# A change to a kernel

A Trainium2 kernel in Tile for eight cores. Each change is traced through the code before it is run; then its result is given, and at the end why.

## The inputs

From the reference program:

~~~python
D_MODEL = 1024
BATCH = 1
SEQ = 512
DEPTH = 1
CHUNK = 64
ATT_HEADS = 8
ATT_KV_HEADS = 2
HEAD_DIM = 64
WINDOW = 128
WIN_CHUNKS = WINDOW // CHUNK
ATT_WIDTH = ATT_HEADS * HEAD_DIM
KV_WIDTH = ATT_KV_HEADS * HEAD_DIM
SSD_INNER = D_MODEL
SSD_HEAD_DIM = 64
SSD_HEADS = SSD_INNER // SSD_HEAD_DIM
SSD_GROUPS = 2
SSD_STATE = 64
CONV_WIDTH = 4
SSD_CONV_DIM = SSD_INNER + 2 * SSD_GROUPS * SSD_STATE
DT_MIN = 0.001
DT_MAX = 0.1
N_EXPERT_GROUPS = 4
EXPERTS_PER_GROUP = 8
N_EXPERTS = N_EXPERT_GROUPS * EXPERTS_PER_GROUP
TOP_K_INNER = 2
D_FF_EXPERT = 256
PLE_DIM = 256
LN_EPS = 1e-5
RMS_EPS = 1e-5
DN_ALPHA = (2 * DEPTH) ** 0.25
DN_BETA = (8 * DEPTH) ** -0.25
NEG_INF = -1e30
IN_PROJ_DIM = ATT_WIDTH + 2 * KV_WIDTH + SSD_INNER + SSD_CONV_DIM + SSD_HEADS + 2 * D_MODEL
kernel_name = 'hybrid_swa_ssd_hmoe_deepnorm'
~~~

The reference program's inputs, by name, type and shape, before any split over the cores:

~~~text
x: bfloat16 [1, 512, 1024]
p: bfloat16 [1, 1, 512, 256]
ln0_w: bfloat16 [1024]
ln0_b: bfloat16 [1024]
w_in: bfloat16 [1, 1024, 5136]
b_gate: bfloat16 [1, 2, 1024]
conv_w: bfloat16 [1, 4, 1280]
conv_b: bfloat16 [1, 1280]
dt_bias: bfloat16 [1, 16]
a_log: bfloat16 [1, 16]
d_skip: bfloat16 [1, 16]
ssd_norm_w: bfloat16 [1, 1024]
sinks: bfloat16 [1, 8]
w_out_attn: bfloat16 [1, 512, 1024]
w_out_ssd: bfloat16 [1, 1024, 1024]
w_out: bfloat16 [1, 1024, 1024]
ln1_w: bfloat16 [1, 1024]
ln1_b: bfloat16 [1, 1024]
w_router_group: bfloat16 [1, 1024, 4]
b_router_group: bfloat16 [1, 4]
w_router_expert: bfloat16 [1, 1024, 32]
b_router_expert: bfloat16 [1, 32]
w_exp_gate: bfloat16 [1, 4, 8, 1024, 256]
w_exp_up: bfloat16 [1, 4, 8, 1024, 256]
w_exp_down: bfloat16 [1, 4, 8, 256, 1024]
w_ple: bfloat16 [1, 256, 1024]
w_ple_gate: bfloat16 [1, 1024, 1024]
b_ple_gate: bfloat16 [1, 1024]
ln2_w: bfloat16 [1, 1024]
ln2_b: bfloat16 [1, 1024]
~~~

## The kernel

This version passes the check below.

~~~python
import numpy as np
import ml_dtypes
from concourse import mybir
import concourse.bass as bass
BF = mybir.dt.bfloat16
F32 = mybir.dt.float32
AF = mybir.ActivationFunctionType
OP = mybir.AluOpType
AX = mybir.AxisListType
C8 = ("core_a", "core_b", "hbm")
GROUPS = [list(range(8))]
ALPHA = 2.0 ** 0.25
NEG = -1e30
CAP = 64
CAP2 = 32
PIECES = {(0, 1): 2, (0, 3): 2, (1, 1): 2, (1, 2): 1, (1, 3): 1}
def input_shard_spec():
    exp = (None, ("core_a", "core_b"), "hbm", None, None)
    return {
        "p": (None, None, C8, None),
        "b_gate": (None, None, C8),
        "dt_bias": (None, C8),
        "a_log": (None, C8),
        "d_skip": (None, C8),
        "sinks": (None, C8),
        "w_exp_gate": exp,
        "w_exp_up": exp,
        "w_exp_down": exp,
    }
def _consts():
    i = np.arange(128)
    ident = np.eye(128, dtype=np.float32)
    ustrict = (i[:, None] < i[None, :]).astype(np.float32)
    uincl = (i[:, None] <= i[None, :]).astype(np.float32)
    ones = np.ones((128, 384), np.float32)
    iota = np.broadcast_to(np.arange(CAP, dtype=np.float32), (128, CAP))
    maskneg = np.where(i[None, :] >= i[:, None], 0.0, NEG).astype(np.float32)
    sel = np.zeros((128, 4, 64), np.float32)
    for p in range(128):
        for b in range(4):
            sel[p, b, 4 * (p % 16) + b] = 1.0
    cb = np.concatenate([ident, uincl, ones, maskneg, ustrict, iota, sel.reshape(128, 256)], axis=1).astype(ml_dtypes.bfloat16)
    cf = np.concatenate([ident, np.roll(ident, 64, axis=1)], axis=1).astype(np.float32)
    q = np.arange(128)[:, None]
    j = np.arange(256)[None, :]
    dist = np.abs(128 + q - j).astype(np.float32)
    rel = j // 64 - q // 64
    valid = (rel == 1) | (rel == 2)
    ab = np.stack([np.where(valid, -(2.0 ** -(h + 1)) * dist, NEG) for h in range(8)]).astype(np.float32)
    par = np.stack([np.broadcast_to(np.array([1.0 - h % 2, h % 2], np.float32), (128, 2)) for h in range(8)])
    ab = np.concatenate([ab, par], axis=2).astype(np.float32)
    return cb, cf, ab
def kernel(tc, ins, outs):
    E = mybir.EngineType
    with tc.manual_schedule(engines={E.Activation, E.PE, E.DVE, E.SP}):
        _body(tc, ins, outs)
def _body(tc, ins, outs):
    nc = tc.nc
    pid = nc.partition_id()
    grp = nc.snap(pid // 4) if hasattr(nc, "snap") else pid // 4
    cb_np, cf_np, ab_np = _consts()
    cb_d = nc.inline_tensor(cb_np, name="c_bf")
    cf_d = nc.inline_tensor(cf_np, name="c_f32")
    ab_d = nc.inline_tensor(ab_np, name="c_ab")
    wpool_cm = tc.tile_pool(name="w", bufs=1)
    p1_cm = tc.tile_pool(name="ps1", bufs=1, space=bass.MemoryType.PSUM)
    pp_cm = tc.tile_pool(name="ps", bufs=7, space=bass.MemoryType.PSUM)
    with wpool_cm as W, pp_cm as PP, p1_cm as P1:
        def ps(name, shape=(128, 512), dt=F32):
            return PP.tile(list(shape), dt, tag="ps", name=name)
        def ps1(name, shape=(128, 512), dt=F32):
            return P1.tile(list(shape), dt, tag="ps1", name=name)
        share = {"rowx": "xx", "s3x": "wo", "r3x": "ws", "xsl": "pe", "sgx": "thx", "ax": "thb", "r2": "hT", "s3": "wp", "r3": "wa", "r4": "ws", "wed": "xx", "PTx": "pTs", "axT": "dg", "h2": "wg", "Pm": "MM", "PT": "LL", "xg": "sc",
                 "ysl": "rowm", "gs": "pe", "h1f": "pTs", "sg": "ho", "h1p": "dg", "sq": "qT", "yn": "kT",
                 "att": "xsT", "yw": "xdt", "s4": "sz", "pre": "thx", "s2": "thb", "h1b": "thz", "act": "Bt", "h1": "Gb", "ga": "rowm", "ex": "d1x",
                 "pu": "Ct", "h1c": "rsB", "gsc": "xp", "sgm": "zs"}
        def sb(name, shape, dt=BF):
            return W.tile(list(shape), dt, name=name, tag="t_" + share.get(name, name))
        xx = sb("xx", [128, 2, 4, 1024])
        x, xn = xx[:, 0], xx[:, 1]
        xv = ins["x"][0].rearrange("(b p) d -> p b d", p=128)
        cb = sb("cb", [128, cb_np.shape[1]])
        cf = sb("cf", [128, cf_np.shape[1]], F32)
        va = sb("va", [16, 128])
        vr = sb("vr", [34, 128])
        cbr = sb("cbr", [1, 256])
        srow = sb("srow", [1, 8])
        sd, ad, gd = nc.sync.dma_start, nc.scalar.dma_start, nc.gpsimd.dma_start
        rowv = lambda ap, k: ap.rearrange("(k p) -> k p", k=k)
        cw = ins["conv_w"][0]
        cbv = ins["conv_b"][0]
        ad(out=x[:, 0, :], in_=xv[:, 0, :])
        sd(out=cb[:, 0:128], in_=cb_d[:, 0:128])
        sd(out=x[:, 1, :], in_=xv[:, 1, :])
        ad(out=x[:, 2, :], in_=xv[:, 2, :])
        sd(out=va[0:8, :], in_=rowv(ins["ln0_w"][:], 8))
        sd(out=va[8:16, :], in_=rowv(ins["ln0_b"][:], 8))
        sd(out=x[:, 3, :], in_=xv[:, 3, :])
        nc.scalar.preload_act_table_set("natural_log_exp_and_others")
        sd(out=cb[:, 128:768], in_=cb_d[:, 128:768])
        sd(out=vr[0:4, :], in_=cw[:, bass.ds(pid * 128, 128)])
        sd(out=vr[4:8, :].rearrange("j (u c) -> j u c", u=2), in_=cw[:, 1024:1280].rearrange("j (u g c) -> j u g c", u=2, g=2)[:, :, bass.ds(grp, 1), :].squeeze(2))
        sd(out=srow[:, 0:2], in_=ins["dt_bias"][:, :])
        sd(out=srow[:, 2:4], in_=ins["a_log"][:, :])
        sd(out=srow[:, 4:6], in_=ins["d_skip"][:, :])
        sd(out=srow[:, 6:7], in_=ins["sinks"][:, :])
        sd(out=vr[8:10, :], in_=ins["b_gate"][0])
        sd(out=vr[10:18, :], in_=rowv(ins["ssd_norm_w"][0], 8))
        sd(out=vr[18:26, :], in_=rowv(ins["ln1_w"][0], 8))
        sd(out=vr[26:34, :], in_=rowv(ins["ln1_b"][0], 8))
        sd(out=cbr[:, 0:128], in_=cbv[bass.ds(pid * 128, 128)].unsqueeze(0))
        sd(out=cbr[:, 128:256].rearrange("o (u c) -> o u c", u=2), in_=cbv[1024:1280].rearrange("(o u g c) -> o u g c", o=1, u=2, g=2)[:, :, bass.ds(grp, 1), :].squeeze(2))
        ident, uincl, ones_b = (cb[:, 128 * j:128 * (j + 1)] for j in range(3))
        ux = cb[:, 128:640]
        maskneg, ustr = cb[:, 640:768], cb[:, 768:896]
        iota = cb[:, 896:896 + CAP]
        sel = cb[:, 896 + CAP:896 + CAP + 256].rearrange("p (b t) -> p b t", b=4)
        identf, swapf = (cf[:, 128 * j:128 * (j + 1)] for j in range(2))
        wi = ins["w_in"][0].rearrange("(k p) c -> p k c", p=128)
        wp = sb("wp", [128, 4, 8, 128])
        wx, wbc, wqk, wz = (wp[:, j] for j in range(4))
        wvd = sb("wvd", [128, 8, 66])
        wg = sb("wg", [128, 2, 8, 128])
        gd(out=wqk[:, :, 0:64], in_=wi[:, :, bass.ds(pid * 64, 64)])
        gd(out=wqk[:, :, 64:128], in_=wi[:, :, bass.ds(grp * 64 + 512, 64)])
        gd(out=wvd[:, :, 64:66], in_=wi[:, :, bass.ds(pid * 2 + 3072, 2)])
        gd(out=wvd[:, :, 0:64], in_=wi[:, :, bass.ds(grp * 64 + 640, 64)])
        gd(out=wx, in_=wi[:, :, bass.ds(pid * 128 + 1792, 128)])
        for u in range(2):
            gd(out=wbc[:, :, 64 * u:64 * u + 64], in_=wi[:, :, bass.ds(grp * 64 + 2816 + 128 * u, 64)])
        ab = sb("ab", [128, 258], F32)
        sd(out=ab[:], in_=ab_d[bass.ds(pid, 1)].squeeze(0))
        sd(out=cf[:], in_=cf_d[:, :])
        sd(out=cb[:, 768:], in_=cb_d[:, 768:])
        flight = []
        def big(out, in_, depth=3, after=None):
            i = nc.sync.dma_start(out=out, in_=in_)
            for j in ([flight[-depth]] if len(flight) >= depth else []) + ([after] if after is not None else []):
                tc.add_manual_dep(i.ins, j.ins.name, mybir.DependencyInfo(mybir.DependencyClass.Sync, mybir.DependencyReason.DATA), reason="bounded prefetch")
            flight.append(i)
        big(wz, wi[:, :, bass.ds(pid * 128 + 768, 128)])
        for j in range(2):
            big(wg[:, j], wi[:, :, bass.ds(pid * 128 + 3088 + 1024 * j, 128)])
        wa = sb("wa", [128, 4, 1024])
        big(wa[:], ins["w_out_attn"][0].rearrange("(r p) c -> p r c", p=128))
        ws = sb("ws", [128, 8, 1024])
        wsv = ins["w_out_ssd"][0].rearrange("(r p) c -> p r c", p=128)
        for j in range(4):
            big(ws[:, 2 * j:2 * j + 2], wsv[:, 2 * j:2 * j + 2])
        wo = sb("wo", [128, 8, 1024])
        wov = ins["w_out"][0].rearrange("(r p) c -> p r c", p=128)
        for j in range(4):
            big(wo[:, 2 * j:2 * j + 2], wov[:, 2 * j:2 * j + 2])
        xo = sb("xo", [128, 512])
        for c in range(2):
            cs = slice(512 * c, 512 * c + 512)
            hs = slice(64 * c, 64 * c + 64)
            gd(out=xo[hs, :], in_=ins["x"][0][bass.ds(pid * 64, 64), cs])
        wrb = sb("wrb", [128, 8, 36])
        gd(out=wrb[:, :, 0:4], in_=ins["w_router_group"][0].rearrange("(k p) c -> p k c", p=128))
        gd(out=wrb[:, :, 4:36], in_=ins["w_router_expert"][0].rearrange("(k p) c -> p k c", p=128))
        rb = sb("rb", [1, 36])
        gd(out=rb[:, 0:4], in_=ins["b_router_group"][:, :])
        gd(out=rb[:, 4:36], in_=ins["b_router_expert"][:, :])
        brow = sb("brow", [1, 1024])
        gd(out=brow[:], in_=ins["b_ple_gate"][0:1, :])
        po = sb("po", [64, 256])
        gd(out=po[:], in_=ins["p"][0, 0])
        names = ("ln0_w", "ln0_b", "ln1_w", "ln1_b", "ln2_w", "ln2_b")
        rows = {nm: sb("row_" + nm, [128, 512]) for nm in names[2:]}
        rowx = sb("rowx", [1, 4, 1024])
        rowz = sb("rowz", [1, 2, 1024])
        def load_rows():
            for j, nm in enumerate(names):
                gd(out=rowx[:, j, :] if j < 4 else rowz[:, j - 4, :], in_=ins[nm][:].unsqueeze(0) if j < 2 else ins[nm][0:1, :])
        cn = sb("cn", [128, 8], F32)
        nc.vector.memset(cn[:, 0:1], 1e-5)
        nc.vector.memset(cn[:, 1:2], -0.5)
        one5 = sb("one5", [128, 512])
        nc.vector.memset(one5[:], 1.0)
        xp = sb("xp", [128, 2, 516])
        nc.vector.memset(xp[:, :, 0:3], 0.0)
        def warm(name, n, pool=ps1):
            pw_ = pool("warm" + name)
            for _ in range(n):
                nc.tensor.matmul(pw_[:], one5[:, 0:128], one5[:], start=True, stop=True)
        def spread(j, pool, n=0):
            pr_ = pool("prow_%d" % j)
            for _ in range(n):
                nc.tensor.matmul(pr_[:], one5[:, 0:128], one5[:], start=True, stop=True)
            for c in range(2):
                nc.tensor.matmul(pr_[64 * c:64 * c + 64, :], ones_b[0:1, 0:64], (rowx[:, j] if j < 4 else rowz[:, j - 4])[:, 512 * c:512 * c + 512], start=True, stop=True, skip_group_check=True)
            return pr_
        def rstd_act(var_ap, out_ap, scale=1.0):
            nc.scalar.activation(out_ap, var_ap, AF.Ln, scale=scale, bias=cn[0:out_ap.shape[0], 0:1])
            nc.scalar.activation(out_ap, out_ap, AF.Exp, scale=-0.5)
        st0 = sb("st0", [128, 4, 2, 6], F32)
        mv0 = sb("mv0", [128, 4, 2], F32)
        rs0 = sb("rs0", [128, 4], F32)
        sa0 = sb("sa0", [128, 2], F32)
        hT = sb("hT", [128, 8, 512])
        vf = sb("vf", [128, 56], F32)
        def stats0(b):
            for c in range(2):
                nc.vector.bn_stats(st0[:, b, c, :], x[:, b, 512 * c:512 * c + 512])
            nc.vector.bn_aggr(mv0[:, b, :], st0[:, b].rearrange("p a c -> p (a c)"))
        warm("0", 13)
        pT = [ps("pT%d" % u, [128, 2, 512], BF) for u in range(4)]
        pva = ps1("pva", [128, 50], BF)
        def norm0(b):
            nc.vector.tensor_scalar(xn[:, b, :], x[:, b, :], mv0[:, b, 0:1], rs0[:, b:b + 1], OP.subtract, OP.mult)
        def trans0(b):
            for k in range(8):
                nc.tensor.transpose(pT[k // 2][:, k % 2, 128 * b:128 * b + 128], xn[:, b, 128 * k:128 * k + 128], ident)
        stats0(0)
        rstd_act(mv0[:, 0, 1:2], rs0[:, 0:1])
        nc.scalar.activation(xn[:, 2, :], x[:, 2, :], AF.Identity, accum_out=sa0[:, 0:1])
        stats0(1)
        norm0(0)
        rstd_act(mv0[:, 1, 1:2], rs0[:, 1:2])
        nc.scalar.activation(xn[:, 2, :], x[:, 2, :], AF.Square, accum_out=sa0[:, 1:2])
        nc.tensor.transpose(pva[:, 0:16], va[:], ident[0:16, 0:16])
        trans0(0)
        warm("a", 7, ps)
        stats0(3)
        nc.vector.tensor_copy(vf[:, 0:16], pva[:, 0:16])
        rstd_act(mv0[:, 3, 1:2], rs0[:, 3:4])
        nc.vector.tensor_scalar(mv0[:, 2, :], sa0[:], 1.0 / 1024, None, OP.mult)
        nc.vector.scalar_tensor_tensor(sa0[:, 0:1], mv0[:, 2, 0:1], mv0[:, 2, 0:1], mv0[:, 2, 1:2], OP.mult, OP.subtract)
        nc.vector.tensor_scalar(mv0[:, 2, 1:2], sa0[:, 0:1], -1.0, 0.0, OP.mult, OP.max)
        rstd_act(mv0[:, 2, 1:2], rs0[:, 2:3])
        norm0(1)
        trans0(1)
        norm0(3)
        trans0(3)
        norm0(2)
        trans0(2)
        warm("1", 9, ps)
        for k in range(8):
            src = pT[k // 2][:, k % 2, :]
            if k in (0, 1, 6):
                nc.scalar.activation(hT[:, k, :], src, AF.Identity, scale=vf[:, k:k + 1], bias=vf[:, 8 + k:9 + k])
            else:
                nc.vector.tensor_scalar(hT[:, k, :], src, vf[:, k:k + 1], vf[:, 8 + k:9 + k], OP.mult, OP.add)
        load_rows()
        nc.tensor.transpose(pva[:, 16:50], vr[:], ident[0:34, 0:34])
        nc.vector.tensor_copy(vf[:, 16:50], pva[:, 16:50])
        vfb = sb("vfb", [128, 16])
        nc.vector.tensor_copy(vfb[:], pva[:, 34:50])
        dg = sb("dg", [128, 2, 4, 128])
        for c in range(2):
            for j in range(4):
                nc.gpsimd.tensor_scalar(dg[:, c, j, :], ident, vf[:, 16 + 4 * c + j:17 + 4 * c + j], None, OP.mult)
        psr = ps1("psr", [128, 7])
        nc.tensor.matmul(psr[:], ones_b[0:1, :], srow[:, 0:7], start=True, stop=True)
        sv = sb("sv", [128, 8], F32)
        nc.vector.tensor_copy(sv[:, 0:2], psr[:, 0:2])
        nc.scalar.activation(sv[:, 2:4], psr[:, 2:4], AF.Exp)
        for h in range(2):
            nc.vector.tensor_scalar(sv[64 * h:64 * h + 64, 4:5], psr[64 * h:64 * h + 64, 4 + h:5 + h], 0.25, None, OP.mult)
        nc.vector.tensor_copy(sv[:, 6:7], psr[:, 6:7])
        def proj(name, w):
            pt = ps(name)
            for k in range(8):
                nc.tensor.matmul(pt[:], w[:, k, :], hT[:, k, :], start=(k == 0), stop=(k == 7))
            return pt
        pvd = ps("pvd", [128, 4, 66])
        for b in range(4):
            for k in range(8):
                nc.tensor.matmul(pvd[:, b, :], hT[:, k, 128 * b:128 * b + 128], wvd[:, k, :], start=(k == 0), stop=(k == 7))
        pqk = proj("pqk", wqk)
        d1 = sb("d1", [128, 4, 2], F32)
        d2 = sb("d2", [128, 4, 2], F32)
        d3 = sb("d3", [128, 4, 2], F32)
        dtt = sb("dtt", [128, 4, 2], F32)
        dts = sb("dts", [128, 4, 2], F32)
        dA = sb("dA", [128, 4, 2], F32)
        dAb = sb("dAb", [128, 2, 4, 2])
        nc.vector.tensor_tensor(d1[:], pvd[:, :, 64:66], sv[:, 0:2].unsqueeze(1).to_broadcast([128, 4, 2]), OP.add)
        nc.scalar.activation(d2[:], d1[:], AF.Abs)
        nc.scalar.activation(d3[:], d2[:], AF.Exp, scale=-1.0)
        nc.scalar.activation(d2[:], d3[:], AF.Ln, bias=1.0)
        nc.scalar.preload_act_table_set("exp_and_others")
        v = sb("v", [128, 4, 2, 64])
        for u in range(2):
            nc.vector.tensor_scalar(v[:, :, u, :], pvd[:, :, 0:64], ab[:, 256 + u:257 + u], None, OP.mult)
        nc.vector.scalar_tensor_tensor(dtt[:], d1[:], 0.0, d2[:], OP.max, OP.add)
        nc.vector.scalar_tensor_tensor(dA[:], dtt[:], -1.0, sv[:, 2:4].unsqueeze(1).to_broadcast([128, 4, 2]), OP.mult, OP.mult)
        nc.vector.tensor_copy(dAb[:, 0], dA[:])
        nc.vector.tensor_tensor(dAb[:, 1], dA[:], dAb[:, 0], OP.subtract)
        qT = sb("qT", [64, 512])
        kT = sb("kT", [64, 512])
        nc.scalar.activation(qT[:], pqk[0:64, :], AF.Copy)
        nc.vector.tensor_copy(kT[:], pqk[64:128, :])
        px = proj("px", wx)
        nc.scalar.activation(xp[:, 0, 3:515], px[:], AF.Copy)
        pac = ps1("pac", [128, 4, 2])
        for i in range(2):
            nc.tensor.matmul(pac[:], uincl, dAb[:, i], start=(i == 0), stop=False, skip_group_check=True)
        for c in range(3):
            for i in range(2):
                nc.tensor.matmul(pac[:, c + 1:4, :], ones_b, dAb[:, i, c:c + 1, :].to_broadcast([128, 3 - c, 2]), start=False, stop=(c == 2 and i == 1), skip_group_check=True)
        nac = sb("nac", [128, 4, 2], F32)
        nc.vector.tensor_scalar(nac[:], pac[:], -1.0, None, OP.mult)
        prow = [ps("prow0"), ps("prow1")]
        rowm = sb("rowm", [128, 2, 4, 128], F32)
        LL = sb("LL", [128, 2, 1280])
        offs = [0, 512, 896, 1152]
        def prow_mm(h):
            for c in range(4):
                for i in range(2):
                    nc.tensor.matmul(prow[h][:, 128 * c:512], dAb[:, i, c, h:h + 1].to_broadcast([128, 128]), ux[:, 0:512 - 128 * c], start=(c == 0 and i == 0), stop=(c == 3 and i == 1), skip_group_check=True)
        def rowmask(h):
            nc.vector.tensor_tensor(rowm[:, h], prow[h][:].rearrange("p (b l) -> p b l", b=4), maskneg.unsqueeze(1).to_broadcast([128, 4, 128]), OP.add)
        def decay(h):
            for q in range(4):
                if q < 3:
                    nc.scalar.activation(LL[:, h, offs[q] + 128:offs[q] + 512 - 128 * q], prow[h][:, 128 * (q + 1):512], AF.Exp, bias=nac[:, q, h:h + 1])
                nc.scalar.activation(LL[:, h, offs[q]:offs[q] + 128], rowm[:, h, q, :], AF.Exp, bias=nac[:, q, h:h + 1])
        pair_n = []
        def pair_begin(src):
            st = sb("stp%d" % len(pair_n), [128, 12], F32)
            pair_n.append(1)
            nc.vector.bn_stats(st[:, 0:6], src)
            return st
        def pair_end(st, mv, pool=ps1):
            psw = pool("psw%d" % len(pair_n), [128, 6])
            pair_n.append(1)
            nc.tensor.matmul(psw[:], swapf, st[:, 0:6], start=True, stop=True)
            nc.vector.tensor_copy(st[:, 6:12], psw[:])
            nc.vector.bn_aggr(mv, st[:])
        def pair_stats(src, mv):
            pair_end(pair_begin(src), mv)
        mvo = sb("mvo", [128, 2], F32)
        rso = sb("rso", [128, 1], F32)
        ho = sb("ho", [128, 512], F32)
        prow_mm(0)
        rowmask(0)
        decay(0)
        sc = sb("sc", [128, 4, 256], F32)
        nc.gpsimd.memset(sc[:, 0, 0:128], NEG)
        psc = [ps("psc0", [128, 2, 256]), ps("psc1", [128, 2, 256])]
        for i in range(4):
            k0 = max(0, 128 * (i - 1))
            c0 = 128 if i == 0 else 0
            nc.tensor.matmul(psc[i // 2][:, i % 2, c0:256], qT[:, 128 * i:128 * i + 128], kT[:, k0:128 * (i + 1)], start=True, stop=True)
        prow_mm(1)
        pbc = proj("pbc", wbc)
        nc.vector.scalar_tensor_tensor(sc[:, 0, 128:256], psc[0][:, 0, 128:256], 0.125, ab[:, 128:256], OP.mult, OP.add)
        nc.vector.scalar_tensor_tensor(sc[:, 1, :], psc[0][:, 1, :], 0.125, ab[:, 0:256], OP.mult, OP.add)
        nc.vector.scalar_tensor_tensor(sc[:, 2:4, :], psc[1][:], 0.125, ab[:, 0:256].unsqueeze(1).to_broadcast([128, 2, 256]), OP.mult, OP.add)
        rowmask(1)
        nc.vector.tensor_copy(xp[:, 1, 3:515], pbc[:])
        mx = sb("mx", [128, 4], F32)
        nmx = sb("nmx", [128, 4], F32)
        es = sb("es", [128, 4], F32)
        sm = sb("sm", [128, 4], F32)
        nc.vector.tensor_reduce(mx[:], sc[:], AX.X, OP.max)
        nc.vector.tensor_scalar(nmx[:], mx[:], sv[:, 6:7], -1.0, OP.max, OP.mult)
        hbg = sb("hbg", [128, 2], F32)
        nc.vector.tensor_scalar(hbg[:], vf[:, 24:26], 0.5, None, OP.mult)
        nc.vector.tensor_scalar(dts[:], dtt[:], 0.0625, None, OP.mult)
        ddg = sb("ddg", [128, 128])
        nc.vector.tensor_scalar(ddg[:], ident, sv[:, 4:5], None, OP.mult)
        def conv(name, c):
            pt = ps(name)
            for j in range(4):
                nc.tensor.matmul(pt[:], dg[:, c, j, :], xp[:, c, j:j + 512], start=(j == 0), stop=False)
            nc.tensor.matmul(pt[:], cbr[:, 128 * c:128 * c + 128], one5[0:1, :], start=False, stop=True)
            return pt
        pcx = conv("pcx", 0)
        pcb = conv("pcb", 1)
        decay(1)
        xsT = sb("xsT", [128, 512])
        thx = sb("thx", [128, 512])
        Bt = sb("Bt", [64, 512])
        Ct = sb("Ct", [64, 512])
        thb = sb("thb", [128, 512])
        pe = sb("pe", [128, 4, 256])
        def pexp(i):
            nc.scalar.activation(pe[:, i, :], sc[:, i, :], AF.Exp, bias=nmx[:, i:i + 1], accum_out=sm[:, i:i + 1])
        nc.scalar.activation(thx[:], pcx[:], AF.Tanh, scale=0.5)
        nc.scalar.activation(es[:], nmx[:], AF.Exp, bias=sv[:, 6:7])
        pexp(0)
        nc.scalar.activation(thb[:], pcb[:], AF.Tanh, scale=0.5)
        for i in range(1, 4):
            pexp(i)
        nc.vector.scalar_tensor_tensor(xsT[:], thx[:], 1.0, pcx[:], OP.add, OP.mult)
        st_o = pair_begin(xo[:])
        pxs = ps("pxs", [128, 4, 128], BF)
        for b in range(4):
            nc.tensor.transpose(pxs[:, b, :], xsT[:, 128 * b:128 * b + 128], ident)
        def half(pt, w, ks):
            for k in ks:
                nc.tensor.matmul(pt[:], w[:, k, :], hT[:, k, :], start=(k == 0), stop=(k == 7))
        pgt0 = ps("pgt0")
        half(pgt0, wg[:, 0], range(4))
        nc.vector.scalar_tensor_tensor(Bt[:], thb[0:64, :], 1.0, pcb[0:64, :], OP.add, OP.mult)
        nc.vector.scalar_tensor_tensor(Ct[:], thb[64:128, :], 1.0, pcb[64:128, :], OP.add, OP.mult)
        pg = [ps("pg0"), ps("pg1"), ps("pg2", [128, 256])]
        gap = [pg[0][:], pg[1][:, 0:384], pg[2][:], pg[1][:, 384:512]]
        for q in range(4):
            nc.tensor.matmul(gap[q], Bt[:, 128 * q:128 * q + 128], Ct[:, 128 * q:512], start=True, stop=True)
        half(pgt0, wg[:, 0], range(4, 8))
        pz = ps("pz")
        half(pz, wz, range(5))
        xdt = sb("xdt", [128, 4, 2, 64])
        nc.vector.tensor_tensor(xdt[:], pxs[:].rearrange("p b (h e) -> p b h e", h=2), dts[:].unsqueeze(3).to_broadcast([128, 4, 2, 64]), OP.mult)
        nc.vector.tensor_tensor(sm[:], sm[:], es[:], OP.add)
        nc.vector.reciprocal(es[:], sm[:])
        MM = sb("MM", [128, 2, 1280])
        Gb = sb("Gb", [128, 1280])
        for q in range(4):
            n = 512 - 128 * q
            nc.scalar.activation(Gb[:, offs[q]:offs[q] + n], gap[q], AF.Copy)
            nc.vector.tensor_tensor(MM[:, :, offs[q]:offs[q] + n], Gb[:, offs[q]:offs[q] + n].unsqueeze(1).to_broadcast([128, 2, n]), LL[:, :, offs[q]:offs[q] + n], OP.mult)
        for i in range(4):
            nc.vector.tensor_scalar(pe[:, i, :], pe[:, i, :], es[:, i:i + 1], None, OP.mult)
        pT2 = ps("pT2", [128, 8, 128], BF)
        for i in range(4):
            if i > 0:
                nc.tensor.transpose(pT2[:, 2 * i, :], pe[:, i, 0:128], ident)
            nc.tensor.transpose(pT2[:, 2 * i + 1, :], pe[:, i, 128:256], ident)
        half(pz, wz, range(5, 8))
        sz = sb("sz", [128, 512])
        thz = sb("thz", [128, 512])
        s1g = [sb("s1g%d" % j, [128, 8, 64]) for j in range(2)]
        s1t = sb("s1t", [128, 8, 64])
        s1y = sb("s1y", [128, 8, 64])
        r1g = [sb("r1g%d" % j, [128, 8, 64]) for j in range(2)]
        r1t = sb("r1t", [128, 8, 64])
        r1y = sb("r1y", [128, 8, 64])
        st8 = lambda ap: ap.rearrange("p (s t) -> p s t", s=8)
        nc.scalar.activation(s1g[0][:], st8(pgt0[:]), AF.Tanh, scale=0.5, bias=hbg[:, 0:1])
        nc.scalar.activation(thz[:], pz[:], AF.Tanh, scale=0.5)
        pTs = sb("pTs", [128, 8, 128])
        nc.scalar.activation(pTs[:, 1:8, :], pT2[:, 1:8, :], AF.Copy)
        nc.vector.scalar_tensor_tensor(sz[:], thz[:], 1.0, pz[:], OP.add, OP.mult)
        py = ps("py")
        nc.tensor.matmul(py[:], ddg[:], xsT[:], start=True, stop=False, skip_group_check=True)
        for q in range(4):
            n = 512 - 128 * q
            for h in range(2):
                nc.tensor.matmul(py[64 * h:64 * h + 64, 128 * q:512], xdt[:, q, h, :], MM[:, h, offs[q]:offs[q] + n], start=False, stop=(q == 3), skip_group_check=True)
        nc.scalar.preload_act_table_set("natural_log_exp_and_others")
        s1y_ready = nc.vector.tensor_tensor(s1y[:], st8(py[:]), st8(sz[:]), OP.mult)
        pair_end(st_o, mvo[:])
        def row(j, nm):
            pr = spread(j, ps)
            nc.scalar.activation(rows[nm][:], pr[:], AF.Copy)
        pgt1 = ps("pgt1")
        half(pgt1, wg[:, 1], range(2))
        pat = ps("pat")
        for i in range(4):
            if i > 0:
                nc.tensor.matmul(pat[:, 128 * i:128 * i + 128], v[:, i - 1].rearrange("p u d -> p (u d)"), pTs[:, 2 * i, :], start=True, stop=False)
            nc.tensor.matmul(pat[:, 128 * i:128 * i + 128], v[:, i].rearrange("p u d -> p (u d)"), pTs[:, 2 * i + 1, :], start=(i == 0), stop=True)
        half(pgt1, wg[:, 1], range(2, 8))
        s1t_ready = nc.vector.tensor_copy(s1t[:], st8(pat[:]))
        nc.gpsimd.tensor_scalar(rso[:], mvo[:, 1:2], 1e-5, None, OP.add)
        nc.gpsimd.tensor_tensor(rso[:], rso[:], cn[:, 1:2], OP.pow)
        with tc.collective(replica_groups=GROUPS, shared_outs=[r1g[0][:], r1g[1][:], r1t[:], r1y[:]], sems=4) as cc:
            A2A = dict(rearrange="R p S f -> S p R f")
            tiles = ((r1y, s1y), (r1g[0], s1g[0]), (r1t, s1t), (r1g[1], s1g[1]))
            e1 = [cc.remote_dma_broadcast_einops(tiles[n][0][:], tiles[n][1][:], remote_sem=cc.sems[n], **A2A) for n in range(3)]
            for n in range(3):
                cc.wait_inc(cc.sems[n], e1[n], acquire=[tiles[n][0][:]])
            sq = sb("sq", [128, 8, 64])
            nc.scalar.activation(sq[:], r1y[:], AF.Square)
            yw = sb("yw", [128, 8, 64])
            nc.vector.tensor_tensor(yw[:], r1y[:], vf[:, 26:34].unsqueeze(2).to_broadcast([128, 8, 64]), OP.mult)
            prs = ps("prs", [128, 2, 64])
            for g in range(2):
                for r in range(4):
                    nc.tensor.matmul(prs[:, g, :], ones_b, sq[:, 4 * g + r, :], start=(r == 0), stop=(r == 3))
            row01 = [spread(j, ps) for j in range(2)]
            rsn = sb("rsn", [128, 2, 64], F32)
            rstd_act(prs[:], rsn[:], scale=1.0 / 512)
            nc.scalar.preload_act_table_set("exp_and_others")
            s1g_ready = nc.scalar.activation(s1g[1][:], st8(pgt1[:]), AF.Tanh, scale=0.5, bias=hbg[:, 1:2])
            nc.scalar.preload_act_table_set("natural_log_exp_and_others")
            e1.append(cc.remote_dma_broadcast_einops(tiles[3][0][:], tiles[3][1][:], remote_sem=cc.sems[3], **A2A))
            cc.wait_inc(cc.sems[3], e1[3], acquire=[tiles[3][0][:]])
        att = sb("att", [128, 4, 64])
        rpair = r1t[:].rearrange("p (r u) f -> p r u f", u=2)
        nc.vector.tensor_tensor(att[:], rpair[:, :, 0], rpair[:, :, 1], OP.add)
        yn = sb("yn", [128, 2, 4, 64])
        nc.vector.tensor_tensor(yn[:], yw[:].rearrange("p (g r) t -> p g r t", g=2), rsn[:].unsqueeze(2).to_broadcast([128, 2, 4, 64]), OP.mult)
        wrl = sb("wrl", [128, 8, 36], F32)
        nc.vector.tensor_tensor(wrl[:], wrb[:], vf[:, 34:42].unsqueeze(2).to_broadcast([128, 8, 36]), OP.mult)
        pya = ps("pya", [128, 8, 64])
        for j in range(8):
            for r in range(4):
                nc.tensor.matmul(pya[:, j, :], wa[:, r, 128 * j:128 * j + 128], att[:, r, :], start=(r == 0), stop=(r == 3))
        wpl = sb("wpl", [128, 2, 1024])
        big(wpl[:], ins["w_ple"][0].rearrange("(k p) c -> p k c", p=128), 2)
        wpg = sb("wpg", [128, 8, 1024])
        wpv = ins["w_ple_gate"][0].rearrange("(k p) c -> p k c", p=128)
        weg = sb("weg", [128, 4, 8, 256])
        weu = sb("weu", [128, 4, 8, 256])
        wed = sb("wed", [128, 4, 2, 1024])
        def load_gate(e, after=None):
            big(weg[:, e], ins["w_exp_gate"][0, 0, e].rearrange("(k p) f -> p k f", p=128), 2, after)
        def load_up(e, after=None):
            big(weu[:, e], ins["w_exp_up"][0, 0, e].rearrange("(k p) f -> p k f", p=128), 2, after)
        def load_ple(j):
            big(wpg[:, 2 * j:2 * j + 2], wpv[:, 2 * j:2 * j + 2], 2)
        load_gate(0)
        load_up(0, s1t_ready)
        load_gate(1)
        load_up(1, s1g_ready)
        load_ple(0)
        load_ple(1)
        load_gate(2)
        load_up(2)
        pys = [ps("pys%d" % u, [128, 4, 64]) for u in range(2)]
        for j in range(8):
            for r in range(8):
                nc.tensor.matmul(pys[j // 4][:, j % 4, :], ws[:, r, 128 * j:128 * j + 128], yn[:, r // 4, r % 4, :], start=(r == 0), stop=(r == 7))
        ga = sb("ga", [128, 512], F32)
        gs = sb("gs", [128, 512], F32)
        pre = sb("pre", [128, 8, 64])
        v3 = lambda t: t[:].rearrange("p (r t) -> p r t", r=8)
        nc.vector.scalar_tensor_tensor(v3(ga), r1g[0][:], 1.0, pya[:], OP.add, OP.mult)
        nc.vector.scalar_tensor_tensor(ho[:], xo[:], mvo[:, 0:1], row01[0][:], OP.subtract, OP.mult)
        nc.vector.scalar_tensor_tensor(ho[:], ho[:], rso[:], row01[1][:], OP.mult, OP.add)
        nc.gpsimd.tensor_scalar(ho[:], ho[:], ALPHA, None, OP.mult)
        for u in range(2):
            us = slice(4 * u, 4 * u + 4)
            nc.vector.scalar_tensor_tensor(v3(gs)[:, us], r1g[1][:, us], 1.0, pys[u][:], OP.add, OP.mult)
            nc.vector.tensor_tensor(pre[:, us], v3(ga)[:, us], v3(gs)[:, us], OP.add)
        h1p = sb("h1p", [128, 512], F32)
        h1c = sb("h1c", [128, 512], F32)
        h1 = sb("h1", [128, 512], F32)
        mv1 = sb("mv1", [128, 2], F32)
        nmu = sb("nmu", [128, 1], F32)
        rs1 = sb("rs1", [128, 1], F32)
        row(2, "ln1_w")
        row(3, "ln1_b")
        pm = ps("pm")
        for r in range(8):
            for c in range(2):
                nc.tensor.matmul(pm[64 * c:64 * c + 64, :], pre[:, r, :], wo[:, r, 512 * c:512 * c + 512], start=(r == 0), stop=(r == 7), skip_group_check=True)
        pob = sb("pob", [128, 2, 64])
        ppo = ps("ppo", [128, 2, 64], BF)
        for k in range(2):
            nc.tensor.transpose(ppo[:, k, :], po[:, 128 * k:128 * k + 128], ident[0:64, 0:64])
        pws = ps("pws", [64, 2, 36])
        for j in range(2):
            for k in range(8):
                nc.tensor.matmul(pws[:, j, :], vfb[:, 8 * j + k:8 * j + k + 1].to_broadcast([128, 64]), wrb[:, k, :], start=(k == 0), stop=(j == 0 and k == 7))
        nc.tensor.matmul(pws[:, 1, :], ones_b[0:1, 0:64], rb[:], start=False, stop=True)
        wsum = sb("wsum", [64, 2, 36], F32)
        nc.vector.scalar_tensor_tensor(h1p[:], pm[:], 0.5, ho[:], OP.mult, OP.add)
        ph = ps("ph", [128, 4, 128])
        for k in range(4):
            nc.tensor.transpose(ph[:, k, :], h1p[:, 128 * k:128 * k + 128], identf)
        h1f = sb("h1f", [128, 4, 128], F32)
        nc.scalar.activation(h1f[:], ph[:], AF.Copy)
        st_h = pair_begin(h1p[:])
        nc.vector.tensor_copy(pob[:], ppo[:])
        nc.vector.tensor_copy(wsum[:], pws[:])
        pair_end(st_h, mv1[:])
        rstd_act(mv1[:, 1:2], rs1[:])
        nc.vector.tensor_scalar(nmu[:], mv1[:, 0:1], -1.0, None, OP.mult)
        plg = ps("plg", [64, 36])
        for k in range(8):
            nc.tensor.matmul(plg[:], h1f[:, k % 4, 64 * (k // 4):64 * (k // 4) + 64], wrl[:, k, :], start=(k == 0), stop=(k == 7))
        nc.vector.scalar_tensor_tensor(h1c[:], h1p[:], mv1[:, 0:1], rows["ln1_w"][:], OP.subtract, OP.mult)
        s2 = sb("s2", [128, 512])
        r2 = sb("r2", [128, 4, 1024])
        r2m = sb("r2m", [128, 4, 32])
        r2w = sb("r2w", [128, 4, 32])
        s2m = sb("s2m", [64, 32])
        s2w = sb("s2w", [64, 32])
        with tc.collective(replica_groups=GROUPS, shared_outs=[r2[:], r2m[:], r2w[:]], sems=4) as cc:
            AGP = dict(repeat="R (a b) f -> S (R a) b f", sizes={"b": 4})
            def send_h(c):
                return cc.remote_dma_broadcast_einops(r2[:, :, 512 * c:512 * c + 512], s2[64 * c:64 * c + 64, :], remote_sem=cc.sems[c], **AGP)
            lg = sb("lg", [64, 36], F32)
            nc.vector.scalar_tensor_tensor(lg[:], wsum[:, 0, :], nmu[0:64, :], plg[:], OP.mult, OP.add)
            nc.vector.scalar_tensor_tensor(lg[:], lg[:], rs1[0:64, :], wsum[:, 1, :], OP.mult, OP.add)
            t1 = sb("t1", [64, 16], F32)
            nc.vector.tensor_reduce(t1[:, 0:1], lg[:, 0:4], AX.X, OP.max)
            gm = sb("gm", [64, 4], F32)
            nc.vector.tensor_scalar(gm[:], lg[:, 0:4], t1[:, 0:1], NEG, OP.is_lt, OP.mult)
            el = sb("el", [64, 4, 8], F32)
            nc.vector.tensor_tensor(el[:], lg[:, 4:36].rearrange("p (g e) -> p g e", g=4), gm[:].unsqueeze(2).to_broadcast([64, 4, 8]), OP.add)
            elf = el[:].rearrange("p g e -> p (g e)")
            m8 = sb("m8", [64, 8], F32)
            nc.vector.max(m8[:], elf)
            nc.vector.tensor_scalar(s2m[:], elf, m8[:, 1:2], None, OP.is_ge)
            im = cc.remote_dma_broadcast_einops(r2m[:], s2m[:], remote_sem=cc.sems[2], **AGP)
            s2_ready = nc.vector.scalar_tensor_tensor(s2[:], h1c[:], rs1[:], rows["ln1_b"][:], OP.mult, OP.add)
            i0 = send_h(0)
            i1 = send_h(1)
            cc.wait_inc(cc.sems[2], im, acquire=[r2m[:]])
            load_gate(3, s2_ready)
            load_up(3)
            for e in range(4):
                big(wed[:, e], ins["w_exp_down"][0, 0, e].rearrange("(k p) d -> p k d", p=128), 2, s2_ready)
            for j in (2, 3):
                load_ple(j)
            ppl = ps("ppl")
            for k in range(2):
                for c in range(2):
                    nc.tensor.matmul(ppl[64 * c:64 * c + 64, :], pob[:, k, :], wpl[:, k, 512 * c:512 * c + 512], start=(k == 0), stop=(k == 1), skip_group_check=True)
            warm("2", 4)
            h1b = sb("h1b", [128, 4, 128])
            phb = ps("phb", [128, 4, 128], BF)
            for k in range(4):
                nc.tensor.transpose(phb[:, k, :], s2[:, 128 * k:128 * k + 128], ident)
            nc.scalar.activation(h1b[:], phb[:], AF.Copy)
            nc.vector.tensor_scalar(t1[:, 1:2], t1[:, 0:1], -1.0, None, OP.mult)
            nc.vector.tensor_scalar(t1[:, 3:4], m8[:, 0:1], -1.0, None, OP.mult)
            eg = sb("eg", [64, 4], F32)
            ex = sb("ex", [64, 32], F32)
            nc.scalar.activation(eg[:], lg[:, 0:4], AF.Exp, bias=t1[:, 1:2], accum_out=t1[:, 2:3])
            nc.scalar.activation(ex[:], elf, AF.Exp, bias=t1[:, 3:4])
            nc.scalar.activation(t1[:, 4:5], m8[:, 1:2], AF.Exp, bias=t1[:, 3:4])
            nc.scalar.preload_act_table_set("exp_and_others")
            h2 = sb("h2", [128, 512], F32)
            sg = sb("sg", [128, 512], F32)
            pgl = ps1("pgl")
            def ple(k):
                for c in range(2):
                    nc.tensor.matmul(pgl[64 * c:64 * c + 64, :], h1b[:, k % 4, 64 * (k // 4):64 * (k // 4) + 64], wpg[:, k, 512 * c:512 * c + 512], start=False, stop=(k == 7), skip_group_check=True)
            mk = sb("mk", [128, 4, 4])
            nc.vector.tensor_copy(mk[:], r2m[:, :, bass.ds(pid * 4, 4)])
            ppos = ps("ppos", [128, 4, 4])
            nc.tensor.matmul(ppos[:], ustr, mk[:], start=True, stop=False, skip_group_check=True)
            for c in range(3):
                nc.tensor.matmul(ppos[:, c + 1:4, :], ones_b, mk[:, c:c + 1, :].to_broadcast([128, 3 - c, 4]), start=False, stop=(c == 2), skip_group_check=True)
            pct = ps("pct", [128, 32])
            for b in range(4):
                nc.tensor.matmul(pct[:], ones_b, r2m[:, b, :], start=(b == 0), stop=(b == 3))
            for c in range(2):
                nc.tensor.matmul(pgl[64 * c:64 * c + 64, :], ones_b[0:1, 0:64], brow[:, 512 * c:512 * c + 512], start=True, stop=False, skip_group_check=True)
            for k in range(4):
                ple(k)
            far = sb("far", [128, 4, 4], F32)
            nc.vector.tensor_scalar(far[:], mk[:], -1.0, -8192.0, OP.add, OP.mult)
            pos = sb("pos", [128, 4, 4], F32)
            posb = sb("posb", [128, 4, 4])
            nc.vector.tensor_tensor(posb[:], ppos[:], far[:], OP.add)
            cmh = sb("cmh", [128, 4, 4])
            Pm = sb("Pm", [128, 4, 4, CAP])
            def slots(cap):
                Pv = Pm[:].rearrange("p b e c -> p (b e c)")[:, 0:16 * cap].rearrange("p (b e c) -> p b e c", b=4, e=4)
                for b in range(4):
                    nc.vector.tensor_tensor(Pv[:, b], iota[:, 0:cap].unsqueeze(1).to_broadcast([128, 4, cap]), posb[:, b, :].unsqueeze(2).to_broadcast([128, 4, cap]), OP.is_equal)
            slots(CAP)
            nc.vector.tensor_tensor(pos[:], ppos[:], far[:], OP.add)
            nc.vector.tensor_scalar(t1[:, 5:6], t1[:, 4:5], 1.0, t1[:, 2:3], OP.add, OP.mult)
            nc.vector.reciprocal(t1[:, 6:7], t1[:, 5:6])
            nc.vector.scalar_tensor_tensor(s2w[:], ex[:], t1[:, 6:7], s2m[:], OP.mult, OP.mult)
            iw = cc.remote_dma_broadcast_einops(r2w[:], s2w[:], remote_sem=cc.sems[3], **AGP)
            cc.wait_inc(cc.sems[0], i0, acquire=[r2[:, :, 0:512]])
            cc.wait_inc(cc.sems[1], i1, acquire=[r2[:, :, 512:1024]])
            cc.wait_inc(cc.sems[3], iw, acquire=[r2w[:]])
        cmax = sb("cmax", [128, 1], F32)
        cint = sb("cint", [128, 1], mybir.dt.int32)
        nc.vector.tensor_reduce(cmax[:], pct[:], AX.X, OP.max)
        nc.vector.tensor_copy(cint[:], cmax[:])
        pu = sb("pu", [128, 512])
        nc.vector.tensor_scalar(pu[:], ppl[:], 0.5, None, OP.mult)
        nc.vector.scalar_tensor_tensor(h1[:], h1c[:], rs1[:], rows["ln1_b"][:], OP.mult, OP.add)
        xg = sb("xg", [128, 8, 4 * CAP])
        act = sb("act", [128, 4, 2, CAP])
        PT = sb("PT", [128, 2, 4, 128])
        wsl = sb("wsl", [128, 2], F32)
        ysl = sb("ysl", [128, 2, 1024])
        s3 = sb("s3", [128, 2, 4, 512])
        r3 = sb("r3", [128, 2, 4, 512])
        sgm = sb("sgm", [128, 2, CAP], F32)
        cnts = []
        def moe_pass(cap, send):
            n, per = 4 * cap // 128, 128 // cap
            flat = lambda t, k: t[:].rearrange(k)
            Pf = flat(Pm, "p b e c -> p (b e c)")[:, 0:16 * cap].rearrange("p (b s) -> p b s", b=4)
            xv = flat(xg, "p k s -> p (k s)")[:, 0:32 * cap].rearrange("p (k s) -> p k s", k=8)
            av = flat(act, "p e f c -> p (e f c)")[:, 0:8 * cap].rearrange("p (e f c) -> p e f c", e=4, f=2)
            for k in range(0, 8, 2):
                pt = ps("pgx%d" % k, [128, 2, 4 * cap])
                for kk in range(2):
                    for b in range(4):
                        nc.tensor.matmul(pt[:, kk, :], r2[:, b, 128 * (k + kk):128 * (k + kk) + 128], Pf[:, b], start=(b == 0), stop=(b == 3))
                if k % 4 == 0:
                    nc.scalar.activation(xv[:, k:k + 2, :], pt[:], AF.Copy)
                else:
                    nc.vector.tensor_copy(xv[:, k:k + 2, :], pt[:])
            pPT = ps("pPT", [128, 4 * n, 128], BF)
            for i in range(n):
                for b in range(4):
                    nc.tensor.transpose(pPT[:, 4 * i + b, :], Pf[:, b, 128 * i:128 * i + 128], ident)
            nc.vector.tensor_copy(cmh[:], r2w[:, :, bass.ds(pid * 4, 4)])
            nc.vector.tensor_copy(PT[:, 0:n].rearrange("p i b t -> p (i b) t"), pPT[:])
            for e in range(4):
                pgu = [ps("pgg%d" % e, [128, 2, cap]), ps("pgu%d" % e, [128, 2, cap])]
                for t, w in ((0, weg), (1, weu)):
                    for f in range(2):
                        for k in range(8):
                            nc.tensor.matmul(pgu[t][:, f, :], w[:, e, k, 128 * f:128 * f + 128], xv[:, k, cap * e:cap * e + cap], start=(k == 0), stop=(k == 7))
                nc.scalar.activation(sgm[:, :, 0:cap], pgu[0][:], AF.Tanh, scale=0.5)
                nc.vector.scalar_tensor_tensor(sgm[:, :, 0:cap], sgm[:, :, 0:cap], 1.0, pgu[0][:], OP.add, OP.mult)
                nc.vector.tensor_tensor(av[:, e], sgm[:, :, 0:cap], pgu[1][:], OP.mult)
                if e == 0:
                    pw = ps("pw", [128, n, 4])
                    for i in range(n):
                        for b in range(4):
                            nc.tensor.matmul(pw[:, i, :], Pf[:, b, 128 * i:128 * i + 128], cmh[:, b, :], start=(b == 0), stop=(b == 3))
                if e == 1:
                    for i in range(n):
                        for j in range(per):
                            js = slice(cap * j, cap * j + cap)
                            nc.vector.tensor_scalar(wsl[js, i:i + 1], pw[js, i, per * i + j:per * i + j + 1], 0.5, None, OP.mult)
            cnts.append(nc.values_load(cint[0:1, 0:1], min_val=0, max_val=512))
            with tc.If(cnts[0] > CAP):
                nc.vector.memset(s3x[:], 0.0)
                nc.vector.tensor_scalar(pos[:], pos[:], -float(CAP - CAP2), None, OP.add)
                with tc.For_i(0, (cnts[0] - CAP + (CAP2 - 1)) // CAP2, 1):
                    nc.vector.tensor_scalar(pos[:], pos[:], -float(CAP2), None, OP.add)
                    nc.vector.tensor_copy(posb[:], pos[:])
                    overflow_pass()
                send_x()
            for i in range(n):
                for c in range(2):
                    pd = ps("pd%d%d" % (i, c))
                    for f in range(2):
                        for j in range(per):
                            e = per * i + j
                            nc.tensor.matmul(pd[cap * j:cap * j + cap, :], av[:, e, f, :], wed[:, e, f, 512 * c:512 * c + 512], start=(f == 0), stop=(f == 1), skip_group_check=True)
                    if c == 0:
                        nc.scalar.activation(ysl[:, i, 512 * c:512 * c + 512], pd[:], AF.Copy, scale=wsl[:, i:i + 1])
                    else:
                        nc.vector.tensor_scalar(ysl[:, i, 512 * c:512 * c + 512], pd[:], wsl[:, i:i + 1], None, OP.mult)
            for c in range(2):
                if c == 1:
                    for k in range(4, 8):
                        ple(k)
                for b in range(4):
                    po_ = ps("po%d%d" % (b, c))
                    for i in range(n):
                        nc.tensor.matmul(po_[:], PT[:, i, b, :], ysl[:, i, 512 * c:512 * c + 512], start=(i == 0), stop=(i == n - 1))
                    dst = s3[:, c, b, :]
                    if (b + c) % 2 == 0:
                        nc.scalar.activation(dst, po_[:], AF.Copy)
                    else:
                        nc.vector.tensor_copy(dst, po_[:])
                    if (c, b) in PIECES:
                        send(c, b)
                    if (c, b) == (1, 1):
                        nc.scalar.activation(sg[:], pgl[:], AF.Tanh, scale=0.5)
                    if (c, b) == (1, 3):
                        nc.vector.scalar_tensor_tensor(sg[:], sg[:], 1.0, pu[:], OP.add, OP.mult)
                        nc.vector.scalar_tensor_tensor(h2[:], h1[:], ALPHA, sg[:], OP.mult, OP.add)
        s3x = sb("s3x", [128, 2, 4, 512])
        r3x = sb("r3x", [128, 2, 4, 512])
        PTx = sb("PTx", [128, 4, 128])
        axT = sb("axT", [128, 2, 128])
        wsx = sb("wsx", [128, 1], F32)
        xs_ = sb("xsl", [128, 2, 512])
        sgx = sb("sgx", [128, 256], F32)
        ax = sb("ax", [128, 256])
        def overflow_pass():
            n = 4 * CAP2
            Px = Pm[:].rearrange("p b e c -> p (b e c)")[:, 0:4 * n].rearrange("p (b s) -> p b s", b=4)
            xf = xg[:].rearrange("p k s -> p (k s)")[:, 0:8 * n].rearrange("p (k s) -> p k s", k=8)
            yx = ysl[:].rearrange("p i d -> p (i d)")[:, 0:1024].rearrange("p (c d) -> p c d", c=2)
            slots(CAP2)
            for c in range(2):
                pt = ps("pox%d" % c)
                for b in range(4):
                    nc.tensor.matmul(pt[:], Px[:, b], r2[:, b, 512 * c:512 * c + 512], start=(b == 0), stop=(b == 3))
                if c == 0:
                    nc.scalar.activation(xs_[:, c, :], pt[:], AF.Copy)
                else:
                    nc.vector.tensor_copy(xs_[:, c, :], pt[:])
            pw = ps("pwx", [128, 4])
            for b in range(4):
                nc.tensor.matmul(pw[:], Px[:, b], cmh[:, b, :], start=(b == 0), stop=(b == 3))
            for e in range(4):
                es_ = slice(CAP2 * e, CAP2 * e + CAP2)
                nc.vector.tensor_scalar(wsx[es_, :], pw[es_, e:e + 1], 0.5, None, OP.mult)
            pxt = ps("pxt", [128, 8, n], BF)
            for k in range(8):
                nc.tensor.transpose(pxt[:, k, :], xs_[:, k // 4, 128 * (k % 4):128 * (k % 4) + 128], ident)
            nc.scalar.activation(xf[:, 0:4, :], pxt[:, 0:4, :], AF.Copy)
            nc.vector.tensor_copy(xf[:, 4:8, :], pxt[:, 4:8, :])
            pPx = ps("pPx", [128, 4, 128], BF)
            for b in range(4):
                nc.tensor.transpose(pPx[:, b, :], Px[:, b], ident)
            nc.vector.tensor_copy(PTx[:], pPx[:])
            pgx = [ps("pggx", [128, 256]), ps("pgux", [128, 256])]
            for t, w in ((0, weg), (1, weu)):
                for k in range(8):
                    for e in range(4):
                        nc.tensor.matmul(pgx[t][CAP2 * e:CAP2 * e + CAP2, :], xf[:, k, CAP2 * e:CAP2 * e + CAP2], w[:, e, k, :], start=(k == 0), stop=(k == 7), skip_group_check=True, tile_position=(0, CAP2 * e))
            th = sgx[:]
            nc.scalar.activation(th, pgx[0][:], AF.Tanh, scale=0.5)
            nc.vector.scalar_tensor_tensor(th, th, 1.0, pgx[0][:], OP.add, OP.mult)
            nc.vector.scalar_tensor_tensor(ax[:], th, wsx[:], pgx[1][:], OP.mult, OP.mult)
            pax = ps("pax", [128, 2, 128], BF)
            for f in range(2):
                nc.tensor.transpose(pax[:, f, :], ax[:, 128 * f:128 * f + 128], ident)
            af = axT[:]
            nc.vector.tensor_copy(af, pax[:])
            for c in range(2):
                pd = ps("pdx%d" % c)
                for f in range(2):
                    for e in range(4):
                        nc.tensor.matmul(pd[CAP2 * e:CAP2 * e + CAP2, :], af[:, f, CAP2 * e:CAP2 * e + CAP2], wed[:, e, f, 512 * c:512 * c + 512], start=(f == 0), stop=(f == 1), skip_group_check=True, tile_position=(0, CAP2 * e))
                if c == 0:
                    nc.scalar.activation(yx[:, c, :], pd[:], AF.Copy)
                else:
                    nc.vector.tensor_copy(yx[:, c, :], pd[:])
            for c in range(2):
                for b in range(4):
                    po_ = ps("pox%d%d" % (b, c))
                    nc.tensor.matmul(po_[:], PTx[:, b, :], yx[:, c, :], start=True, stop=(b % 2 == 0))
                    dst = s3x[:, c, b, :]
                    if b % 2 == 0:
                        nc.vector.tensor_tensor(dst, dst, po_[:], OP.add)
                    else:
                        nc.tensor.matmul(po_[:], ident, dst, start=False, stop=True)
                        nc.scalar.activation(dst, po_[:], AF.Copy)
        RS = dict(rearrange="R (S a) b f -> S (R a) b f", sizes={"a": 16})
        def collect(name, r):
            pf = ps(name)
            for c in range(2):
                for b in range(4):
                    nc.tensor.matmul(pf[64 * c:64 * c + 64, :], sel[:, b, :], r[:, c, b, :], start=(b == 0), stop=(b == 3), skip_group_check=True)
            nc.vector.tensor_tensor(h2[:], h2[:], pf[:], OP.add)
        with tc.collective(replica_groups=GROUPS, shared_outs=[r3[:], r3x[:]], sems=6) as cc:
            incs = []
            def send(c, b):
                bs = slice(b + 1 - PIECES[c, b], b + 1)
                incs.append((c, bs, cc.remote_dma_broadcast_einops(r3[:, c, bs], s3[:, c, bs], remote_sem=cc.sems[len(incs)], **RS)))
            def send_x():
                inc = cc.remote_dma_broadcast_einops(r3x[:].rearrange("p c b f -> p (c b) f"), s3x[:].rearrange("p c b f -> p (c b) f"), remote_sem=cc.sems[5], **RS)
                cc.wait_inc(cc.sems[5], inc, acquire=[r3x[:]])
            moe_pass(CAP, send)
            for n, (c, bs, inc) in enumerate(incs):
                cc.wait_inc(cc.sems[n], inc, acquire=[r3[:, c, bs]])
        row_ps = [spread(4, ps), spread(5, ps)]
        for j in range(2):
            nc.scalar.activation(rows[names[4 + j]][:], row_ps[j][:], AF.Copy)
        nc.scalar.preload_act_table_set("natural_log_exp_and_others")
        with tc.If(cnts[0] > CAP):
            collect("pfx", r3x)
        warm("4", 5)
        collect("pf", r3)
        mv2 = sb("mv2", [128, 2], F32)
        rs2 = sb("rs2", [128, 1], F32)
        pair_stats(h2[:], mv2[:])
        rstd_act(mv2[:, 1:2], rs2[:])
        s4 = sb("s4", [128, 512])
        nc.vector.scalar_tensor_tensor(h2[:], h2[:], mv2[:, 0:1], rows["ln2_w"][:], OP.subtract, OP.mult)
        nc.vector.scalar_tensor_tensor(s4[:], h2[:], rs2[:], rows["ln2_b"][:], OP.mult, OP.add)
        r4 = sb("r4", [128, 4, 1024])
        with tc.collective(replica_groups=GROUPS, shared_outs=[r4[:]], sems=2) as cc:
            incs = [cc.remote_dma_broadcast_einops(r4[:, :, 512 * c:512 * c + 512], s4[64 * c:64 * c + 64, :], remote_sem=cc.sems[c], repeat="R (a b) f -> S (R a) b f", sizes={"b": 4}) for c in range(2)]
            for c in range(2):
                cc.wait_inc(cc.sems[c], incs[c], acquire=[r4[:, :, 512 * c:512 * c + 512]])
        ov = outs[0][0].rearrange("(p b) f -> p b f", b=4)
        for c in range(2):
            nc.sync.dma_start(out=ov[:, :, 512 * c:512 * c + 512], in_=r4[:, :, 512 * c:512 * c + 512])
~~~

## The check

Each version is built for the chip and then run in the instruction-level simulator with its race detector on. The run must end, and the outputs must be finite and agree with the reference within bounds. A version can fail by a data race, a semaphore race, a deadlock, NaN or inf, wrong values, a read of memory that it has not written, or a refusal by the build. The simulator fills memory that was never written with NaN and refuses most reads of bytes that still belong to an earlier tile. Tile gives a tile its slot at its first write; tiles of one tag take their slots in the order in which the code first writes them, while other ready work may be reordered; a deadlock over slots is found when the kernel is built.

## Change 1, to the kernel above

~~~diff
--- before.py
+++ after.py
@@ -714,6 +714,7 @@
                         for j in range(per):
                             js = slice(cap * j, cap * j + cap)
                             nc.vector.tensor_scalar(wsl[js, i:i + 1], pw[js, i, per * i + j:per * i + j + 1], 0.5, None, OP.mult)
+            warm("x", 2, ps)
             cnts.append(nc.values_load(cint[0:1, 0:1], min_val=0, max_val=512))
             with tc.If(cnts[0] > CAP):
                 nc.vector.memset(s3x[:], 0.0)
~~~

### Trace

1. The diff has one hunk. In `moe_pass`, after the `for e in range(4)` loop and before `cnts.append(nc.values_load(...))`, it adds `warm("x", 2, ps)`. This touches one new PSUM tile `warmx` of pool `PP`, tag "ps" (7 slots), shape [128, 512] F32. It adds two PE matmuls that read `one5`. No semaphore, SBUF tag or index is altered.

2. Is the call well formed? `def warm(name, n, pool=ps1)` does `pw_ = pool("warm" + name)`, and `ps` supplies its default shape and dtype. `ps` is a closure of `_body`, visible inside `moe_pass`. The other names are warm0, warma, warm1, warm2 and warm4. `moe_pass(CAP, send)` is called once, so `warmx` is created once. No name repeats.

3. Are the operands legal? Stationary is `one5[:, 0:128]`, bf16, 128 columns. Moving is `one5[:]`, 128 x 512 bf16. The output is 512 fp32 = 2048 bytes, exactly one bank. Both inputs start at partition 0 in SBUF and the output is in PSUM, which TensorE may write.

4. Does `one5` still hold ones here? Its tag is "t_one5". The values of `share` are checked for "one5": xx, wo, ws, pe, thx, thb, hT, wp, wa, pTs, dg, wg, MM, LL, sc, rowm, ho, qT, kT, xsT, xdt, sz, thz, Bt, Gb, d1x, Ct, rsB, xp, zs. None matches. The only writer is `nc.vector.memset(one5[:], 1.0)`, and `warm("4", 5)` reads it later still. The bytes are written and belong to this tile.

5. Can the new `start=True` clear a sum that is open? The open group at this point is `pgl`: bias row and `ple(0..3)` are in, and `ple(4..7)` follow with `start=False`. By the Trainium skill's page on PSUM, a `first_mm` clears the whole 2 KiB bank that holds its output, and no other. `pgl` comes from `ps1`, pool `P1` with one bank; `warmx` lies in one of the seven banks of `PP`. 7 + 1 = 8 banks, disjoint, so the partial sum of `pgl` keeps its bits.

6. Does a slot exist for `warmx`? Tiles of "ps" written before it in this pass are pgx0, pgx2, pgx4, pgx6, pPT, pgg0, pgu0, pw, pgg1, pgu1, pgg2, pgu2, pgg3, pgu3.
   First trip e=0: pgg0 is read by Tanh and the `scalar_tensor_tensor`, pgu0 by the `tensor_tensor` into `av[:, 0]`; `pw` is filled. Middle trip e=1: `pw` is read into `wsl`, its last reader. Last trip e=3: pgg3 and pgu3 are read into `sgm` and `av[:, 3]`.
   Earlier ones, `ppl`, `pct`, `ppos` and `phb`, have their last readers (`pu`, `cmax`, `pos`, `h1b`) written before `moe_pass`. Counting seven back from `warmx` gives `pw`, whose readers are the e=1 copies on DVE. These need only PE work already issued. No reader waits for a later PE instruction, so there is no cycle.

7. Does the following `If` suffer? `overflow_pass` and the `pd` tiles now start one slot later. Inside the loop the tiles held at once are few: `pox0`, `pox1`, `pwx`, then `pxt`, `pPx`, then the pair `pggx`/`pgux`, then `pax`, `pdx`, then the `po_` tiles. All have readers inside the pass. No "ps" tile written before the `If` is read within or after it: `av` and `wsl` are SBUF. `warmx` has no reader, so it is free after its own second matmul.

8. Is the reuse of `warmx` ordered? The next tile in its slot is first written by PE, as every "ps" tile is: matmul or transpose. The skill's TensorE page states that MATMULs start and complete in program order, so the later write follows both warm writes. ACT or DVE reads of the new tile wait for its own PE writes. Against the old tile of the slot, the first warm matmul needs the release by its ACT or DVE readers, which Tile puts on the semaphore.

9. Do the two warm matmuls collide with each other? Both are full-array writes on one engine to one bank, in order, with `start=True, stop=True`; there are no differing row tiles. On the same queue the neighbours are the e=3 gate/up matmuls before and the `pd` matmuls, or the branch, after. `values_load` reads `cint`, which nothing here writes. Nothing consumes `warmx`, so no value changes.

10. Weighing: no fault was found. The riskiest new access is the `start=True` write while `pgl` is half summed, closed by `pgl = ps1("pgl")` against `pool=ps` of the new call. The next is slot pressure, closed by the `wsl` copies at e == 1 that free `pw`. The forecast is that the version runs to the end with unchanged outputs, slightly more PE work.

Verdict before the run: it passes the check (chance of passing: 95 in 100).

### Result

The version passed the check.

## Why change 1 passed

A near version deadlocked:

~~~text
concourse.bass_interp.DeadlockException: Deadlock detected!
Tile warmx_1231 (needed by I-1232, InstMatmult from kernel.py::186) is waiting for a slot of tag 'ps1' of pool 'ps1' (bufs=1); all of that tag's slots are held by pgl_952.
If the tiles on a line above must be live at the same time, raise bufs= for their tag or give some of them another tag.
Core 0, ins I-1233, InstMatmult from kernel.py::186 deadlocked waiting for instruction I-1232, InstMatmult from kernel.py::186 to start in instruction I-1233
Core 0, ins I-1237, InstTensorLoad from kernel.py::718 deadlocked waiting for instruction I-1233, InstMatmult from kernel.py::186 to start in instruction I-1237
[cut]
~~~

From that version to this one:

~~~diff
--- before.py
+++ after.py
@@ -715,5 +715,5 @@
                             js = slice(cap * j, cap * j + cap)
                             nc.vector.tensor_scalar(wsl[js, i:i + 1], pw[js, i, per * i + j:per * i + j + 1], 0.5, None, OP.mult)
-            warm("x", 2)
+            warm("x", 2, ps)
             cnts.append(nc.values_load(cint[0:1, 0:1], min_val=0, max_val=512))
             with tc.If(cnts[0] > CAP):
~~~

The place most likely to break is the PSUM slot that `warmx` needs while `pgl` is half summed. `pgl = ps1("pgl")` takes the only buffer of tag ps1 (`bufs=1`). Its bias row and `ple(0..3)` are in, `ple(4..7)` come later in `moe_pass`, and its reader, the Tanh into `sg`, later still.

The near version's `warm("x", 2)` falls to the default `pool=ps1`. Its message says so: `warmx_1231` waits for a slot of tag 'ps1', all held by `pgl_952`; I-1233 and the InstTensorLoad I-1237 wait behind it. That slot is freed only after code written after the warm matmuls, and `tc.manual_schedule` keeps PE in the written order, so the wait closes on itself. The message gives the held slot and the code gives the order: when every slot of its tag is held, a tile must wait until a holder is released, and that release waits for all accesses of the holder, its last reader included.

`warm("x", 2, ps)` asks tag ps instead, with `bufs=7`. Seven tiles back in that tag is `pw`, last read by the `wsl` copies at `e == 1`; no ps tile waits for work behind the warm matmuls. The PSUM page adds that `start=True` clears bits only in its own bank, so the sum in `pgl` survives. `warmx` has no reader, and `one5` is intact. This deadlock is found at build, so nothing would reach a chip.

The trace in hindsight. The forecast was right. Steps 5 and 6 decided it: step 5 separates `pgl` in P1 from `warmx` in PP, 7 + 1 = 8 banks, and step 6 finds a free slot. Recounted, the 14 ps tiles from pgx0 to pgu3 do put `pw` seventh back, with its readers at e == 1. The pass settles slot pressure before and inside the `If` as far as the build goes. Step 5 argued from the bits of `pgl`; the near run shows that the sharper danger in ps1 was the slot itself.

To carry over. When a scratch tile is added through a helper with a default pool, check which tile holds that tag's slot there and whether its last reader is written after the new tile's first write; here the pool argument alone separated a pass from a deadlock.
